# Kernel start-up: order and splitting of the token loads, early weight split, and the order of the first chunk's PSUM evacuation

A Trainium2 kernel in raw Bass, reviewed for correctness before it was run.

## The reference

~~~python
import jax, jax.numpy as jnp
from jax import lax
import numpy as np
D_MODEL = 1024
BATCH = 1
SEQ = 512
DEPTH = 1
DEC_BATCH = 8
DEC_SEQ = 4
PAST_LEN = 4096
PAGE_SIZE = 128
D_CONV = D_MODEL // 2
D_ATTN = D_MODEL - D_CONV
HEAD_DIM = 64
N_HEADS = D_ATTN // HEAD_DIM
N_KV = 2
GQA_R = N_HEADS // N_KV
N_BR = 3
CONV_W = 3
BLK = 64
N_SEL = 16
WINDOW = 512
WIN_QB = 128
NW = WINDOW // WIN_QB
SEL_QC = 32
CMP_HID = HEAD_DIM
D_FF = ((8 * D_MODEL // 3) + 127) // 128 * 128
KV_W = 2 * N_KV * HEAD_DIM
D_IN = 3 * D_CONV + D_ATTN + 3 * KV_W + N_BR * N_HEADS
ALPHA = (2.0 * DEPTH) ** 0.25
BETA = (8.0 * DEPTH) ** -0.25
SCALE = HEAD_DIM ** -0.5
LN_EPS = 1e-5
NEG = -1e30
FORCE = 1e4
kernel_name = 'hybrid_shortconv_nsa_macaron_deepnorm_step'
def layer_norm(x, g, b):
    xf = x.astype(jnp.float32)
    mu = xf.mean(-1, keepdims=True)
    var = jnp.square(xf - mu).mean(-1, keepdims=True)
    return ((xf - mu) * lax.rsqrt(var + LN_EPS) * g + b).astype(x.dtype)
def post_ln(x, sub, g, b):
    return layer_norm(ALPHA * x + sub, g, b)
def swiglu(x, w_gate, w_up, w_down):
    return (jax.nn.silu(x @ w_gate) * (x @ w_up)) @ w_down
def masked_softmax(s, mask):
    s = jnp.where(mask, s.astype(jnp.float32), NEG)
    return jnp.where(mask, jax.nn.softmax(s, axis=-1), 0.0)
def project(h, w_in, b_in):
    n, t = h.shape[:2]
    z = h @ w_in + b_in
    sizes = [D_CONV, D_CONV, D_CONV, D_ATTN, KV_W, KV_W, KV_W]
    cuts = []
    acc = 0
    for s in sizes:
        acc += s
        cuts.append(acc)
    cb, cc, ch, q, kv_cmp, kv_sel, kv_win, g = jnp.split(z, cuts, axis=-1)
    kvshape = (n, t, 2, N_KV, HEAD_DIM)
    gates = jax.nn.sigmoid(g.astype(jnp.float32)).reshape(n, t, N_BR, N_HEADS).astype(h.dtype)
    return (cb, cc, ch, q.reshape(n, t, N_HEADS, HEAD_DIM), kv_cmp.reshape(kvshape),
            kv_sel.reshape(kvshape), kv_win.reshape(kvshape), gates)
def short_conv(u, prev, w_conv):
    t = u.shape[1]
    ext = jnp.concatenate([prev, u], axis=1)
    z = sum(ext[:, i:i + t] * w_conv[i] for i in range(CONV_W))
    return z, ext[:, -(CONV_W - 1):]
def compress(kv, w1, w2, pe):
    n, L = kv.shape[:2]
    nb = L // BLK
    blk = kv[:, :nb * BLK].reshape(n, nb, BLK, 2, N_KV, HEAD_DIM) + pe[:, :, None, :]
    hid = jax.nn.silu(jnp.einsum('nbpcgd,cpdh->nbcgh', blk, w1))
    return jnp.einsum('nbcgh,chd->nbcgd', hid, w2)
def cmp_attn(q, q_pos, kc):
    n, tq = q.shape[:2]
    nb = kc.shape[1]
    qg = q.reshape(n, tq, N_KV, GQA_R, HEAD_DIM)
    s = jnp.einsum('nqgrd,nbgd->ngrqb', qg, kc[:, :, 0]) * SCALE
    blk_end = (jnp.arange(nb) + 1) * BLK - 1
    p = masked_softmax(s, blk_end[None, :] <= q_pos[:, None])
    o = jnp.einsum('ngrqb,nbgd->nqgrd', p.astype(kc.dtype), kc[:, :, 1])
    return o.reshape(n, tq, N_HEADS, HEAD_DIM), p.sum(axis=2)
def select_blocks(imp, q_pos, n_blocks):
    n_cand = max(n_blocks, N_SEL)
    imp = jnp.pad(imp, ((0, 0), (0, 0), (0, 0), (0, n_cand - imp.shape[-1])))
    j = jnp.arange(n_cand)[None, :]
    cur = (q_pos // BLK)[:, None]
    score = jnp.where(j > cur, NEG, imp)
    score = jnp.where((j == 0) | (j == cur) | (j == cur - 1), FORCE, score)
    _, idx = lax.top_k(score, N_SEL)
    return idx
def to_blocks(kv):
    n, t = kv.shape[:2]
    nb = -(-t // BLK)
    kv = jnp.pad(kv, ((0, 0), (0, nb * BLK - t), (0, 0), (0, 0), (0, 0)))
    return kv.reshape(n, nb, BLK, 2, N_KV, HEAD_DIM)
def gather_blocks(new_blocks, idx, n_past_blk, pool_blocks=None, page_table=None):
    n = new_blocks.shape[0]
    nidx = jnp.arange(n)[:, None, None, None]
    gidx = jnp.arange(N_KV)[None, :, None, None]
    j_new = jnp.clip(idx - n_past_blk, 0, new_blocks.shape[1] - 1)
    out = new_blocks[nidx, j_new, :, :, gidx]
    if pool_blocks is not None:
        bpp = PAGE_SIZE // BLK
        jp = jnp.clip(idx, 0, n_past_blk - 1)
        page = jnp.take_along_axis(page_table, (jp // bpp).reshape(n, -1), axis=1).reshape(jp.shape)
        past = pool_blocks[page * bpp + jp % bpp, :, :, gidx]
        out = jnp.where((idx < n_past_blk)[..., None, None, None], past, out)
    return out
def sel_attn(q, q_pos, g, idx):
    n, tq = q.shape[:2]
    qg = q.reshape(n, tq, N_KV, GQA_R, HEAD_DIM)
    k = g[..., 0, :]
    v = g[..., 1, :]
    s = jnp.einsum('nqgrd,ngqspd->ngrqsp', qg, k) * SCALE
    kpos = idx[..., None] * BLK + jnp.arange(BLK)
    mask = (kpos <= q_pos[:, None, None])[:, :, None]
    p = masked_softmax(s.reshape(n, N_KV, GQA_R, tq, -1), mask.reshape(n, N_KV, 1, tq, -1))
    o = jnp.einsum('ngrqk,ngqkd->nqgrd', p.astype(v.dtype), v.reshape(n, N_KV, tq, -1, HEAD_DIM))
    return o.reshape(n, tq, N_HEADS, HEAD_DIM)
def win_attn(q, k, v, q_pos, k_pos):
    n, tq = q.shape[:2]
    qg = q.reshape(n, tq, N_KV, GQA_R, HEAD_DIM)
    s = jnp.einsum('nqgrd,nkgd->ngrqk', qg, k) * SCALE
    d = q_pos[:, None] - k_pos[None, :]
    p = masked_softmax(s, (d >= 0) & (d < WINDOW) & (k_pos[None, :] >= 0))
    o = jnp.einsum('ngrqk,nkgd->nqgrd', p.astype(v.dtype), v)
    return o.reshape(n, tq, N_HEADS, HEAD_DIM)
def win_prompt(q, kv):
    n, t = q.shape[:2]
    nqb = t // WIN_QB
    kvp = jnp.pad(kv, ((0, 0), (WINDOW, 0), (0, 0), (0, 0), (0, 0)))
    kvb = kvp.reshape(n, nqb + NW, WIN_QB, 2, N_KV, HEAD_DIM)
    band = jnp.concatenate([kvb[:, o:o + nqb] for o in range(NW + 1)], axis=2)
    kp = jnp.arange(-WINDOW, t).reshape(nqb + NW, WIN_QB)
    kp = jnp.concatenate([kp[o:o + nqb] for o in range(NW + 1)], axis=1)
    qp = jnp.arange(t).reshape(nqb, WIN_QB)
    def one(args):
        qb, kb, qpb, kpb = args
        return win_attn(qb, kb[:, :, 0], kb[:, :, 1], qpb, kpb)
    o = lax.map(one, (q.reshape(n, nqb, WIN_QB, N_HEADS, HEAD_DIM).swapaxes(0, 1),
                      band.swapaxes(0, 1), qp, kp))
    return o.swapaxes(0, 1).reshape(n, t, N_HEADS, HEAD_DIM)
def merge(gates, o_cmp, o_sel, o_win, y_conv, w_out):
    n, t = y_conv.shape[:2]
    o = (gates[:, :, 0, :, None] * o_cmp + gates[:, :, 1, :, None] * o_sel
         + gates[:, :, 2, :, None] * o_win)
    return jnp.concatenate([o.reshape(n, t, D_ATTN), y_conv], axis=-1) @ w_out
def mix_prompt(h, w_in, b_in, w_conv, cmp_w1, cmp_w2, cmp_pe, w_out):
    n, t = h.shape[:2]
    cb, cc, ch, q, kv_cmp, kv_sel, kv_win, gates = project(h, w_in, b_in)
    z, conv_state = short_conv(cc * ch, jnp.zeros((n, CONV_W - 1, D_CONV), h.dtype), w_conv)
    y_conv = cb * z
    q_pos = jnp.arange(t)
    o_cmp, imp = cmp_attn(q, q_pos, compress(kv_cmp, cmp_w1, cmp_w2, cmp_pe))
    idx = select_blocks(imp, q_pos, -(-t // BLK))
    blocks = to_blocks(kv_sel)
    nc = t // SEL_QC
    def sel_chunk(args):
        qc, pc, ic = args
        return sel_attn(qc, pc, gather_blocks(blocks, ic, 0), ic)
    o_sel = lax.map(sel_chunk, (q.reshape(n, nc, SEL_QC, N_HEADS, HEAD_DIM).swapaxes(0, 1),
                                q_pos.reshape(nc, SEL_QC),
                                idx.reshape(n, N_KV, nc, SEL_QC, N_SEL).transpose(2, 0, 1, 3, 4)))
    o_sel = o_sel.swapaxes(0, 1).reshape(n, t, N_HEADS, HEAD_DIM)
    o_win = win_prompt(q, kv_win)
    out = merge(gates, o_cmp, o_sel, o_win, y_conv, w_out)
    return out, kv_cmp, kv_sel, kv_win[:, -min(WINDOW, t):], conv_state
def mix_sample(h, cmp_pool, sel_pool, win_buf, conv_buf, page_table,
               w_in, b_in, w_conv, cmp_w1, cmp_w2, cmp_pe, w_out):
    n, s = h.shape[:2]
    past = page_table.shape[1] * PAGE_SIZE
    cb, cc, ch, q, kv_cmp, kv_sel, kv_win, gates = project(h, w_in, b_in)
    z, conv_state = short_conv(cc * ch, conv_buf, w_conv)
    y_conv = cb * z
    q_pos = past + jnp.arange(s)
    past_cmp = cmp_pool[page_table].reshape(n, past, 2, N_KV, HEAD_DIM)
    ctx_cmp = jnp.concatenate([past_cmp, kv_cmp], axis=1)
    o_cmp, imp = cmp_attn(q, q_pos, compress(ctx_cmp, cmp_w1, cmp_w2, cmp_pe))
    idx = select_blocks(imp, q_pos, -(-(past + s) // BLK))
    pool_blocks = sel_pool.reshape(-1, BLK, 2, N_KV, HEAD_DIM)
    g = gather_blocks(to_blocks(kv_sel), idx, past // BLK, pool_blocks, page_table)
    o_sel = sel_attn(q, q_pos, g, idx)
    ctx_win = jnp.concatenate([win_buf, kv_win], axis=1)
    k_pos = jnp.arange(past - win_buf.shape[1], past + s)
    o_win = win_attn(q, ctx_win[:, :, 0], ctx_win[:, :, 1], q_pos, k_pos)
    out = merge(gates, o_cmp, o_sel, o_win, y_conv, w_out)
    return out, kv_cmp, kv_sel, ctx_win[:, -min(WINDOW, past + s):], conv_state
def setup_inputs(seed: int = 0) -> dict:
    key = jax.random.key(seed)
    ks = iter(jax.random.split(key, 40))
    def nrm(shape, scale):
        return jax.random.normal(next(ks), shape, jnp.float32) * scale
    n_pages = PAST_LEN // PAGE_SIZE
    n_phys = (5 * DEC_BATCH * n_pages + 3) // 4
    win_rows = min(WINDOW, PAST_LEN)
    d = D_MODEL
    inp = {}
    inp['x_prompt'] = nrm((BATCH, SEQ, d), 1.0)
    inp['x_sample'] = nrm((DEC_BATCH, DEC_SEQ, d), 1.0)
    inp['cache_cmp_kv'] = nrm((DEPTH, n_phys, PAGE_SIZE, 2, N_KV, HEAD_DIM), 1.0)
    inp['cache_sel_kv'] = nrm((DEPTH, n_phys, PAGE_SIZE, 2, N_KV, HEAD_DIM), 1.0)
    inp['state_win_kv'] = nrm((DEPTH, DEC_BATCH, win_rows, 2, N_KV, HEAD_DIM), 1.0)
    inp['state_conv'] = nrm((DEPTH, DEC_BATCH, CONV_W - 1, D_CONV), 1.0)
    perm = jax.random.permutation(next(ks), n_phys)
    inp['page_table'] = perm[:DEC_BATCH * n_pages].reshape(DEC_BATCH, n_pages).astype(jnp.int32)
    inp['ffa_gate'] = nrm((DEPTH, d, D_FF), d ** -0.5)
    inp['ffa_up'] = nrm((DEPTH, d, D_FF), d ** -0.5)
    inp['ffa_down'] = nrm((DEPTH, D_FF, d), BETA * D_FF ** -0.5)
    inp['ln1_g'] = 1.0 + nrm((DEPTH, d), 0.02)
    inp['ln1_b'] = nrm((DEPTH, d), 0.02)
    inp['w_in'] = nrm((DEPTH, d, D_IN), d ** -0.5)
    inp['b_in'] = nrm((DEPTH, D_IN), 0.02)
    inp['w_conv'] = nrm((DEPTH, CONV_W, D_CONV), CONV_W ** -0.5)
    inp['cmp_w1'] = nrm((DEPTH, 2, BLK, HEAD_DIM, CMP_HID), (BLK * HEAD_DIM) ** -0.5)
    inp['cmp_w2'] = nrm((DEPTH, 2, CMP_HID, HEAD_DIM), CMP_HID ** -0.5)
    inp['cmp_pe'] = nrm((DEPTH, BLK, 2, HEAD_DIM), 0.1)
    inp['w_out'] = nrm((DEPTH, d, d), BETA * d ** -0.5)
    inp['ln2_g'] = 1.0 + nrm((DEPTH, d), 0.02)
    inp['ln2_b'] = nrm((DEPTH, d), 0.02)
    inp['ffb_gate'] = nrm((DEPTH, d, D_FF), d ** -0.5)
    inp['ffb_up'] = nrm((DEPTH, d, D_FF), d ** -0.5)
    inp['ffb_down'] = nrm((DEPTH, D_FF, d), BETA * D_FF ** -0.5)
    inp['ln3_g'] = 1.0 + nrm((DEPTH, d), 0.02)
    inp['ln3_b'] = nrm((DEPTH, d), 0.02)
    return inp
def reference(x_prompt, x_sample, cache_cmp_kv, cache_sel_kv, state_win_kv, state_conv, page_table,
              ffa_gate, ffa_up, ffa_down, ln1_g, ln1_b, w_in, b_in, w_conv, cmp_w1, cmp_w2, cmp_pe,
              w_out, ln2_g, ln2_b, ffb_gate, ffb_up, ffb_down, ln3_g, ln3_b):
    yp, ys = x_prompt, x_sample
    pc, psl, pw, pcv, sc, ssl, sw, scv = [], [], [], [], [], [], [], []
    for l in range(DEPTH):
        yp = post_ln(yp, 0.5 * swiglu(yp, ffa_gate[l], ffa_up[l], ffa_down[l]), ln1_g[l], ln1_b[l])
        ys = post_ln(ys, 0.5 * swiglu(ys, ffa_gate[l], ffa_up[l], ffa_down[l]), ln1_g[l], ln1_b[l])
        mp, a, b, c, e = mix_prompt(yp, w_in[l], b_in[l], w_conv[l], cmp_w1[l], cmp_w2[l], cmp_pe[l], w_out[l])
        pc.append(a); psl.append(b); pw.append(c); pcv.append(e)
        ms, a, b, c, e = mix_sample(ys, cache_cmp_kv[l], cache_sel_kv[l], state_win_kv[l], state_conv[l],
                                    page_table, w_in[l], b_in[l], w_conv[l], cmp_w1[l], cmp_w2[l],
                                    cmp_pe[l], w_out[l])
        sc.append(a); ssl.append(b); sw.append(c); scv.append(e)
        yp = post_ln(yp, mp, ln2_g[l], ln2_b[l])
        ys = post_ln(ys, ms, ln2_g[l], ln2_b[l])
        yp = post_ln(yp, 0.5 * swiglu(yp, ffb_gate[l], ffb_up[l], ffb_down[l]), ln3_g[l], ln3_b[l])
        ys = post_ln(ys, 0.5 * swiglu(ys, ffb_gate[l], ffb_up[l], ffb_down[l]), ln3_g[l], ln3_b[l])
    return (yp, ys, jnp.stack(pc), jnp.stack(psl), jnp.stack(pw), jnp.stack(pcv),
            jnp.stack(sc), jnp.stack(ssl), jnp.stack(sw), jnp.stack(scv))
_drawn_inputs = setup_inputs
def setup_inputs(seed=0):
    import zlib
    import numpy as np
    out = dict(_drawn_inputs(seed))
    spreads = {}
    factors = {'cache_cmp_kv': 3.346,
     'cache_sel_kv': 5.694,
     'cmp_pe': 6.684,
     'ln2_g': 2.789,
     'ln2_b': 2.91,
     'ln3_g': 2.86,
     'ln3_b': 2.806}
    for name, (base, spread) in spreads.items():
        noise = np.random.default_rng([zlib.crc32(name.encode()), seed]).standard_normal(out[name].shape)
        drawn = base * np.exp(spread * noise) if base else spread * noise
        out[name] = __import__('jax').numpy.asarray(drawn.astype(out[name].dtype))
    for name, factor in factors.items():
        out[name] = (out[name] * factor).astype(out[name].dtype)
    return out
~~~

## The kernel before

This version passed the check below.

Parts that the change does not touch are left out, as marked.

~~~python
from contextlib import ExitStack
import concourse.bass as bass
from concourse import mybir
F32 = mybir.dt.float32
F32R = mybir.dt.float32r
BF16 = mybir.dt.bfloat16
I32 = mybir.dt.int32
ALU = mybir.AluOpType
ACT = mybir.ActivationFunctionType
AX = mybir.AxisListType.X
DS = bass.ds
D = 1024
SEQ = 512
NB = 8
NQ = 4
NS = NB * NQ
T = SEQ + NS
HALF = T // 2
KC = D // 128
FF = 2816
FT = FF // 128
DC = 512
HD = 64
G = 2
R = 4
NH = G * R
BR = 3
BLK = 64
PAGE = 128
NPG = 32
NPHYS = 320
NBLK = NPG * 2
KVW = 256
QT = SEQ // 128
CH = 4
PC = NPG // CH
WIN = 512
N_SEL = 16
ALPHA = 2.0 ** 0.25
SCALE = HD ** -0.5
EPS = 1e-5
NEG = -1e30
ZC = 3 * DC // 128
ZR = 11
KV0, G0 = 4, 10
OFF_Q = 3 * DC
OFF_KV = OFF_Q + NH * HD
OFF_G = OFF_KV + 3 * KVW
OB = 130
R_LN = 0
R_BC, R_BQ, R_BKV, R_BG = 48, 60, 64, 70
R_WC = 71
USES = {"ffa": (0, 0), "proj": (FT, FT), "out": (FT + 12, FT + 11), "ffb": (FT + 16, FT + 15)}
FILLS = {"ffa": (0, 0), "proj": (FT, FT), "out": (FT + 24, FT + 22), "ffb": (FT + 36, FT + 34)}
PER_FILL = {"ffa": 1, "proj": 2, "out": 3, "ffb": 1}
NT = ZC + ZR
ORDER = (*range(ZC + 4, ZC + 10), *range(ZC, ZC + 4), ZC + 10, *range(4, ZC), *range(4))
AT = {t: (j % 2, j // 2 + 1) for j, t in enumerate(ORDER)}
UP = NPG // 2
GP = 2 * NPG
GROUPS = NB * NPG // GP
QUAD = 4
PW = GP + 1
AFTER = (5, 11, 17)
LOADS = (1, 7, 13, 18)
ONE = 1
C_NCM, C_CSUM, C_M1, C_M2, C_CNT, C_NNM, C_NSUM, C_PNM, C_PSUM = 0, 2, 4, 20, 36, 38, 42, 46, 62
C_MX = 82
C_REC = C_M1
C_F = 120
C_YM, C_YV, C_YS = 0, 8, 16
U = 2 * QT
UNITS = R * U
# ... lines 74 to 85 left out
E_DONE = 4 * FT
KV_STORES = 3 * QT + 2 + NB
ROWS_IN = 2 * 16 * FT
# ... lines 89 to 108 left out
def trunk(nc, x_prompt, x_sample, cache_cmp, cache_sel, state_win, state_conv, page_table,
# ... lines 110 to 113 left out
    with ctx:
        def sb(name, shape, dt=F32, stack=ctx):
            return stack.enter_context(nc.sbuf_tensor(name, shape, dt))
        def sem(name):
            return ctx.enter_context(nc.semaphore(name))
# ... lines 119 to 265 left out
        ps = ctx.enter_context(nc.psum_tensor("ps", [128, 8, 512], F32))
# ... lines 267 to 281 left out
        scaled, normed, norm_hi, norm_lo = sem("scaled"), sem("normed"), sem("norm_hi"), sem("norm_lo")
        z_out = [sem("z_out0"), sem("z_out1")]
        tok_in_psum, tok_out = sem("tok_in_psum"), sem("tok_out")
        stored = sem("stored")
        names = ("dma_first", "dma_cmp_w", "hid_in_psum", "hid_ready", "kc_in_psum",
                 "kc_ready", "x_hi", "x_lo",
                 "bias_ready", "qbd_ready", "ecmp_ready", "pcs_ready", "imp_in_psum", "pct_ready",
                 "ocs_in_psum", "ocs_ready", "sel_ready", "selt_in_psum", "selt_ready", "s_small_in_psum",
                 "maxima_ready", "pnew_ready", "pnewt_in_psum", "pnewt_ready", "onew_in_psum", "onew_ready",
                 "gates_in_psum", "gates_ready", "dma_conv", "u_ready", "conv_ready", "ctok_in_psum", "ctok_ready",
                 "dma_page0_pool", "dma_page1_pool", "hidx_in_psum", "pads_ready", "hid_operand_ready", "hidp_in_psum", "hidp_ready",
                 "kcp_in_psum", "kcp_ready", "rep_in_psum", "vbd_ready", "spt_in_psum", "spt_by_act", "spt_by_dve",
                 "sp_in_psum", "sp_shifted", "ep_ready", "pp_ready", "ptp_in_psum", "ptp_ready", "op_in_psum",
                 "pp_scaled", "op_ready", "qs_ready", "scores", "negmax", "probs", "probs_t", "pt_copied", "pv",
                 "o_added", "dma_page0", "dma_page1", "dma_win0", "dma_win1", "kt_in_psum", "kt_by_act",
                 "kt_by_dve", "s_scores", "s_negmax", "s_probs", "s_probs_t", "s_pt_act", "s_pt_dve", "s_pv0",
                 "s_pv1", "s_o", "masks_ready", "state_stored", "m_ready", "maxima_in_psum", "cb_scaled",
                 "comb_in_psum", "exponents_ready", "powers_ready", "ofin_ready", "ofin_in_psum", "os_ready",
                 "at_hi", "at_lo", "out_added", "residual", "sq_folded", "yt_begun", "row_sum", "row_mean", "row_out")
        q = {name: sem(name) for name in names}
        block = ctx.enter_context(nc.Block())
        def count_from_one(eng, sems):
            for s in sems:
                eng.sem_inc(s, ONE)
        def page_loads(eng, dst, at, first, pool, landed):
            for j in range(0, UP, 8):
                _, numbers = nc.values_load_multi_w_load_instructions(
                    pages_sb[0:1, DS(first + j, 8)], engines=[eng.engine], min_val=0, max_val=NPHYS - 1,
                    skip_runtime_bounds_check_because="the DMA itself checks its bounds")
                for k, page in enumerate(numbers):
                    eng.dma_start(dst[:, DS(at + (j + k), 1), :], pool[0, DS(page, 1)].rearrange("o p c g d -> p o (c g d)")
                                  ).then_inc(landed, 16)
        def landing_loads(eng, b, first):
            _, numbers = nc.values_load_multi_w_load_instructions(
                pages_sb[0:1, DS(first, QUAD)], engines=[eng.engine], min_val=0, max_val=NPHYS - 1,
                skip_runtime_bounds_check_because="the DMA itself checks its bounds")
            for k, page in enumerate(numbers):
                eng.dma_start(landing[b][:, k:k + 1, :], cache_cmp[0, DS(page, 1)].rearrange("o p c g d -> p o (c g d)")
                              ).then_inc(dma_landing[b], 16)
        @block.sync
        def _(sp):
            sp.dma_start(xin[:], x_prompt[0].rearrange("(t p) d -> p t d", p=128)).then_inc(dma_x, 16)
            sp.dma_start(xin_s[:], x_sample.rearrange("n q d -> (n q) d")).then_inc(dma_x, 16)
            def params():
                sp.dma_start(pages_sb[:], page_table.rearrange("(a n) g -> a (n g)", a=1)).then_inc(q["dma_first"], 16)
                sp.wait_ge(prow_clear, 1)
                rows = [(R_LN + 8 * n, a[0].rearrange("(a b) -> a b", b=128))
                        for n, a in enumerate((ln1_g, ln1_b, ln2_g, ln2_b, ln3_g, ln3_b))]
                rows.append((R_BC, b_in[0, 0:OFF_Q].rearrange("(a b) -> a b", b=128)))
                rows.append((R_BKV, b_in[0, OFF_KV:OFF_G].rearrange("(a b) -> a b", b=128)))
                rows.append((R_WC, w_conv[0].rearrange("i (a b) -> (i a) b", b=128)))
                for row, src in rows:
                    sp.dma_start(prow[row:row + src.shape[0], :], src).then_inc(dma_par, 16)
                for g in range(G):
                    sp.dma_start(prow[R_BQ:R_BQ + R, g * HD:g * HD + HD],
                                 b_in[0, OFF_Q + g * R * HD:OFF_Q + (g + 1) * R * HD].rearrange("(r d) -> r d", d=HD)
                                 ).then_inc(dma_par, 16)
                sp.dma_start(prow[R_BG:R_BG + 1, 0:BR * NH],
                             b_in[0, OFF_G:OFF_G + BR * NH].rearrange("(a b) -> a b", a=1)).then_inc(dma_par, 16)
                for h in range(2):
                    sp.dma_start(w2[h * BLK:(h + 1) * BLK, :, :], cmp_w2[0].rearrange("c h d -> h c d")
# ... lines 343 to 352 left out
            def ffa_loads(gate, up, down_w):
# ... lines 354 to 365 left out
                def body(i, j=None, more=2):
                    def pages(k):
                        if j is not None:
                            free_from(permuted, j * 4 + (k - 1 + ONE))
                            landing_loads(sp, k % 2, value(j * (4 * QUAD) + k * QUAD))
                    down(i - 1, 2)
                    if more > 0:
                        gate_up(1, i + 1)
                    pages(0)
                    down(i - 1, 3)
                    pages(1)
                    if more > 1:
                        gate_up(0, i + 2)
                    down(i, 0)
                    pages(2)
                    down(i, 1)
                    pages(3)
                gate_up(0, 0)
                gate_up(1, 0)
                gate_up(0, 1)
                params()
                down(0, 0)
                down(0, 1)
                gate_up(1, 1)
                gate_up(0, 2)
                for i in range(1, 5):
                    body(i, i - 1)
                    compress_weights((i - 1) // 2, (i - 1) % 2)
                done = 5
                for g, first in enumerate(LOADS):
                    if g == 0:
                        continue
                    if first > done:
                        with sp.Fori(done, first) as i:
                            body(i)
                    last = min(first + 4, FT - 2)
                    with sp.Fori(first, last) as i:
# ... lines 403 to 470 left out
            for j, t in enumerate(ORDER):
                s = j % 2
                sp.wait_ge(w_lo[s], USES["proj"][s] + j // 2 + ONE)
                for part in range(2):
# ... lines 475 to 477 left out
                    else:
                        wide = BR * NH if t == NT - 1 else 128
                        k = slice(part * KC // 2, (part + 1) * KC // 2)
                        dst, src = graw[s][:, k, 0:wide], w_in_k[:, k, t * 128:t * 128 + wide]
                    sp.dma_start(dst, src).then_inc(dma_w[s], 16)
# ... lines 483 to 509 left out
            for t in range(KC):
# ... lines 511 to 515 left out
                for g in range(G):
                    sp.dma_start(graw[s][g * HD:(g + 1) * HD, 0:R, :],
                                 w_o[g * R * HD:(g + 1) * R * HD, cols].rearrange("(r d) n -> d r n", d=HD)
                                 ).then_inc(dma_w[s], 16)
                sp.dma_start(graw[s][:, R:KC, :], w_o[DC:D, cols].rearrange("(k p) n -> p k n", p=128)
                             ).then_inc(dma_w[s], 16)
            ffb_loads(ffb_gate, ffb_up, ffb_down)
            n_stored = NB + KV_STORES
            sp.wait_ge(q["row_out"], 1)
            for c in range(4):
                sp.dma_start(y_sample.rearrange("n q d -> (n q) d")[:, c * 256:(c + 1) * 256], yo_s[32 * c:32 * c + 32, :]
                             ).then_inc(stored, 16)
                n_stored += 1
            for t in range(QT):
                for n in range(2):
                    cols = slice(n * 512, (n + 1) * 512)
                    sp.wait_ge(q["row_out"], 2 + 2 * t + n)
                    sp.dma_start(y_prompt[0, t * 128:(t + 1) * 128, cols], yo[t][:, cols]).then_inc(stored, 16)
                    n_stored += 1
            sp.wait_ge(q["state_stored"], 16 * (NB + 1))
            sp.wait_ge(stored, 16 * n_stored)
        @block.gpsimd
        def _(pool):
# ... lines 539 to 564 left out
            pool.affine_select(out=diag[:], in_=diag[:], compare_op=ALU.is_ge, fill=0.0, base=7,
                               pattern=[[8, R], [8 * R, G]], channel_multiplier=-1).then_inc(const_ready, 1)
            def residual(n):
                for k in range(KC):
                    pool.wait_ge(norm_lo, n * KC + k + 1)
                    pool.tensor_scalar(x[:, k, :], x[:, k, :], ALPHA, None, ALU.mult).then_inc(q["residual"], 1)
            pool.wait_ge(xt_in_psum, KC)
            pool.wait_ge(small_in_psum, 1)
# ... lines 573 to 575 left out
            for j in range(NB * NPG // QUAD):
                g, at = divmod(j * QUAD, GP)
                if g and at == 0:
                    pool.wait_ge(q["hid_in_psum"], g)
                pool.wait_ge(dma_landing[j % 2], (j // 2 + 1) * QUAD * 16)
                pool.tensor_copy(perm[:, :, :, at:at + QUAD].rearrange("p x d a -> p a x d"),
                                 landing[j % 2][:].rearrange("p a (x d) -> p a x d", d=HD)).then_inc(permuted, 1)
            residual(0)
            pool.wait_ge(q["kc_in_psum"], GROUPS)
            pool.memset(qbd[:], 0.0)
# ... lines 586 to 599 left out
        @block.tensor
        def _(pe):
            count_from_one(pe, (*d_used, q["s_pv0"], q["s_pv1"], q["pv"], q["s_scores"], q["s_probs_t"]))
            def product(out, hi, lo, xhi, xlo, chunks, ready=None, between=None):
                last = None
                for k in range(chunks):
                    if ready is not None:
                        pe.wait_ge(ready[0], ready[1] + k + 1)
                    for a, b in ((hi, xhi), (hi, xlo), (lo, xhi)):
                        for h in range(2):
                            last = nc.tensor.matmul(
                                out[:, h, 0:HALF], a[:, k, :], b[:, k, h * HALF:(h + 1) * HALF],
                                start=(k == 0 and a is hi and b is xhi),
                                stop=(k == chunks - 1 and a is lo))
                    if between is not None and k < chunks - 1:
                        between(k + 1)
                return last
            def transposed(k):
                if k >= 3:
                    pe.wait_ge(q["x_hi"], k - 2)
                    pe.wait_ge(q["x_lo"], k - 2)
                b = 2 + 2 * (k % 3)
                for t in range(QT):
                    nc.tensor.transpose(ps[:, b, t * 128:(t + 1) * 128], xin[:, t, k * 128:(k + 1) * 128], ident[:])
                nc.tensor.transpose(ps[:, b + 1, 0:NS], xin_s[:, k * 128:(k + 1) * 128],
                                    ident[0:NS, 0:NS]).then_inc(xt_in_psum, 1)
            def hidden_cached(bank, d0, d1):
                for d in range(d0, d1):
                    for h, c in ((0, 0), (1, 1), (0, 1), (1, 0)):
                        rows = slice(h * BLK, (h + 1) * BLK)
                        last = nc.tensor.matmul(
                            ps[c * HD:(c + 1) * HD, bank + h, 0:G * PW], w1[rows, c, d, :],
                            perm[rows, c * G:(c + 1) * G, d, :], start=(d == 0), stop=(d == HD - 1))
                if d1 == HD:
                    last.then_inc(q["hid_in_psum"], 1)
            def compressed(p):
                pe.wait_ge(q["hid_ready"], p + 1)
                for g in range(G):
# ... lines 638 to 644 left out
            def ffa_products():
                uses = USES["ffa"]
                def down(i, par, m):
# ... lines 648 to 653 left out
                    for a, b in ((dhi[s], hh[par]), (dhi[s], hl[par]), (dlo[s], hh[par])):
                        for h in range(2):
                            last = nc.tensor.matmul(ps[:, 4 + 2 * s + h, 0:HALF], a[:], b[:, h * HALF:(h + 1) * HALF],
                                                    start=(a is dhi[s] and b is hh[par]), stop=(a is dlo[s]))
                    last.then_inc(d_used[s], 1)
                def tile(i, par, ready=None, older=True, old=True, group=None, first=None):
                    def step(c):
                        if c == 2 and older:
                            if group is not None:
                                pe.wait_ge(q["hid_ready"], group + 1)
                            down(i - 2, par, KC - 1)
                        if c >= 4 and c % 2 == 0 and old:
                            m = c // 2 - 2
                            if group is not None and m == 2:
                                pe.wait_ge(y_added[1], 4 * (i - 1) + 1 + ONE)
                                compressed(group)
                            if group is not None and m == 3:
                                pe.wait_ge(q["kc_ready"], group + 1)
                            down(i - 1, 1 - par, m)
# ... lines 673 to 704 left out
            def ffb_products():
                uses = USES["ffb"]
                def block(p, par, j, order):
# ... lines 708 to 715 left out
                    for a in range(2):
                        rows = slice(t * 128, (t + 1) * 128)
                        h, l = hh4[2 * par + a], hl4[2 * par + a]
                        for x_part, w_part in ((h, ehi[n]), (l, ehi[n]), (h, elo[n])):
# ... lines 720 to 732 left out
                def rows_back(t):
                    if t == 0:
                        pe.wait_ge(normed, 2 * KC)
                    if t >= 2:
                        pe.wait_ge(q["yt_begun"], t - 1)
                    for k in range(KC):
                        if t < QT:
# ... lines 740 to 757 left out
                def window(i, par, p):
                    def first(c):
                        if c % 4 == 0:
                            if c == 4:
                                pe.wait_ge(q["yt_begun"], QT + 1)
                            block(p, par, c // 4 - 1, row_block)
                        if c == 6:
# ... lines 765 to 779 left out
                for e in range(2 * QT):
                    block(p, 0, e, tail_block)
                    if e == 1:
                        pe.wait_ge(sg_ready, 2 * FT + ONE)
                        pe.wait_ge(q["row_sum"], 1)
                        nc.tensor.matmul(ps[:, 0, 0:1], fold4[:].rearrange("p o r -> p (o r)"), small[:, C_YM:C_YM + 1], start=True, stop=True
                                         ).then_inc(mean_ready, 1)
# ... lines 787 to 791 left out
            def norm_products(n):
# ... lines 793 to 801 left out
                for h in range(2):
# ... lines 803 to 805 left out
                    for k in range(chunks):
                        if h == 0 and k % 4 == 0:
                            pe.wait_ge(sq_ready, 4 * n + k // 4 + 1)
                        if h == 1 and k == 0:
                            pe.wait_ge(q["sq_folded"], n + 1)
                        last = nc.tensor.matmul(ps[:, 4 + h, 0:HALF], mean_w[:], sq[:, k, h * HALF:(h + 1) * HALF],
                                                start=(k == 0), stop=(k == chunks - 1))
# ... lines 813 to 1123 left out
            last.then_inc(q["ofin_in_psum"], 1)
            pe.wait_ge(q["at_lo"], 3)
            for t in range(KC):
                s = t % 2
                pe.wait_ge(w_lo[s], USES["out"][s] + t // 2 + 1 + ONE)
                if t >= 2:
                    pe.wait_ge(q["out_added"], t - 1)
                product(ps[:, 2 * s:2 * s + 2, :], ghi[s], glo[s], xh, xl, KC).then_inc(w_used[s], 1)
            norm_products(1)
            ffb_products()
        @block.scalar
        def _(act):
            count_from_one(act, (sg_ready, hh_ready, q["kt_by_act"], q["s_probs"], q["s_pt_act"]))
            def split_w(s, use, fills):
                act.wait_ge(dma_w[s], fills)
                act.wait_ge(w_used[s], use)
                act.activation(ghi[s][:], graw[s][:], ACT.Copy).then_inc(w_hi[s], 1)
            def split_d(i, m):
                k, s = m // 2, m % 2
                act.wait_ge(dma_d[k % 2], i * 32 + (16 * (k // 2) + 16))
                act.wait_ge(d_used[s], i * 4 + (k + ONE))
                act.activation(dhi[s][:], draw[k % 2][:, s, :], ACT.Copy).then_inc(d_hi[s], 1)
            for k in range(KC):
                act.wait_ge(xt_in_psum, k + 1)
                b = 2 + 2 * (k % 3)
                if k % 2 == 0:
                    act.activation(x[:, k, 0:SEQ], ps[:, b, :], ACT.Copy, scale=ALPHA)
                    act.activation(x[:, k, SEQ:T], ps[:, b + 1, 0:NS], ACT.Copy, scale=ALPHA)
                act.activation(xh[:, k, 0:SEQ], ps[:, b, :], ACT.Copy)
                act.activation(xh[:, k, SEQ:T], ps[:, b + 1, 0:NS], ACT.Copy).then_inc(q["x_hi"], 1)
                if k == 1:
                    split_w(0, 0, 16)
            split_w(1, 0, 16)
            def hid_values(g, bank):
                act.wait_ge(q["hid_in_psum"], g + 1)
                if g == 0:
                    act.wait_ge(q["bias_ready"], 1)
                for h in range(2):
                    last = act.activation(
                        hid.rearrange("p g n (a h) -> p g n a h", h=2)[:, :, :, :, h],
                        ps[:, bank + h, 0:G * PW].rearrange("p (g j) -> p g j", j=PW)[:, :, 0:GP].rearrange(
                            "p g (n a) -> p g n a", a=NPG),
                        ACT.Silu, bias=hid_bias[:])
                last.then_inc(q["hid_ready"], 1)
            def ffa_gates():
                uses, fills = USES["ffa"], FILLS["ffa"]
                def copy_h(j, par):
                    act.wait_ge(ht_ready, j + 1 + ONE)
                    act.activation(hh[par][:], ht[par][:], ACT.Copy).then_inc(hh_ready, 1)
                def tile(i, par, old=True, more=True, group=None):
                    if old:
                        copy_h(i - 1, 1 - par)
                        split_w(1, i + uses[1], (i + (fills[1] + 1)) * 16)
                        split_d(i - 1, 0)
                        if group is not None:
# ... lines 1179 to 1184 left out
                    if more:
                        split_w(0, i + (uses[0] + 1), (i + (fills[0] + 2)) * 16)
                    if old:
                        for m in range(4, KC):
# ... lines 1189 to 1200 left out
            def ffb_gates():
# ... lines 1202 to 1209 left out
                def next_gate(i):
                    split_w(0, i + (uses[0] + 1), (i + (fills[0] + 2)) * 16)
                def this_up(i):
                    split_w(1, i + uses[1], (i + (fills[1] + 1)) * 16)
                def rows_begun(t):
                    act.wait_ge(xt_in_psum, KC + t + 1)
                    if t < QT:
                        act.activation(yt[:, t, :].rearrange("p (b c) -> p b c", b=2),
                                       ps[:, 4 + 2 * (t % 2):6 + 2 * (t % 2), :], ACT.Copy, scale=ALPHA
                                       ).then_inc(q["yt_begun"], 1)
                    else:
                        act.activation(ys[:], ps[:, 4, 0:256], ACT.Copy, scale=ALPHA).then_inc(q["yt_begun"], 1)
                def window(i, par, p, more=True):
                    a, b = 2 - 2 * par, 3 - 2 * par
                    copy_h(i - 1, 1 + 2 * par)
                    this_up(i)
                    split_e(1, p, isinstance(p, int) and p == 0)
                    gate(i, a)
                    next_gate(i)
# ... lines 1229 to 1255 left out
            def rows_scale():
                def deviation(k, part, junk):
                    act.wait_ge(q["row_mean"], k + 1)
                    act.activation(junk, part, ACT.Square, bias=small[:, C_YM + k:C_YM + k + 1],
                                   accum_out=small[:, C_YV + k:C_YV + k + 1]).then_inc(sq_ready, 1)
                p = FT // 2 - 1
                act.wait_ge(y_added[0], tail_added(-1) + ONE)
                act.activation(yo_s, ys[:], ACT.Copy, accum_out=small[:, C_YM:C_YM + 1]).then_inc(q["row_sum"], 1)
                deviation(0, ys[:], squares[:, 0:256])
                for t in range(QT):
                    for e in (2 * t, 2 * t + 1):
                        act.wait_ge(y_added[0], tail_added(e) + ONE)
                    act.activation(yo[t], yt[:, t, :], ACT.Copy, accum_out=small[:, C_YM + 1 + t:C_YM + 2 + t]
                                   ).then_inc(q["row_sum"], 1)
                    if t == 0:
                        act.wait_ge(var_ready, 4 + 1)
# ... lines 1272 to 1403 left out
            act.wait_ge(q["conv_ready"], 4)
            act.activation(xh[:, R:KC, :], yconv[:], ACT.Copy).then_inc(q["at_hi"], 1)
            act.wait_ge(q["o_added"], UNITS)
            act.activation(xh[:, 0:R, 0:SEQ], po[:], ACT.Copy).then_inc(q["at_hi"], 1)
            act.wait_ge(q["exponents_ready"], 1)
            act.activation(chunk_w[:], chunk_w[:], ACT.Exp).then_inc(q["powers_ready"], 1)
# ... lines 1410 to 1412 left out
            act.activation(xh[:, 0:R, SEQ:T], os_sum[:].rearrange("p r n q -> p r (n q)"), ACT.Copy
                           ).then_inc(q["at_hi"], 1)
            for t in range(KC):
                s = t % 2
                if t < 2:
                    act.wait_ge(q["at_lo"], 2)
                split_w(s, USES["out"][s] + t // 2, (FILLS["out"][s] + 3 * (t // 2 + 1)) * 16)
            norm_scale(1)
            ffb_gates()
            rows_scale()
        @block.vector
        def _(dve):
            count_from_one(dve, (*w_lo, *d_lo, *y_added, ht_ready, hl_ready, q["kt_by_dve"], q["s_o"], q["s_pt_dve"]))
            steps = Steps(dve, dve_step)
            def split_w(s, use):
                dve.wait_ge(w_hi[s], use + 1)
                dve.tensor_tensor(glo[s][:], graw[s][:], ghi[s][:].bitcast(F32), ALU.subtract).then_inc(w_lo[s], 1)
            def split_d(i, m):
                k, s = m // 2, m % 2
                dve.wait_ge(d_hi[s], i * 4 + (k + 1))
                dve.tensor_tensor(dlo[s][:], draw[k % 2][:, s, :], dhi[s][:].bitcast(F32), ALU.subtract
                                  ).then_inc(d_lo[s], 1)
            for k in range(KC):
                dve.wait_ge(q["x_hi"], k + 1)
                b = 2 + 2 * (k % 3)
                if k % 2 == 1:
                    dve.tensor_scalar(x[:, k, 0:SEQ], ps[:, b, :], ALPHA, None, ALU.mult)
                    dve.tensor_scalar(x[:, k, SEQ:T], ps[:, b + 1, 0:NS], ALPHA, None, ALU.mult)
                dve.tensor_tensor(xl[:, k, 0:SEQ], ps[:, b, :], xh[:, k, 0:SEQ].bitcast(F32), ALU.subtract)
                dve.tensor_tensor(xl[:, k, SEQ:T], ps[:, b + 1, 0:NS], xh[:, k, SEQ:T].bitcast(F32), ALU.subtract
                                  ).then_inc(q["x_lo"], 1)
                if k == 1:
                    split_w(0, 0)
            split_w(1, 0)
            dve.wait_ge(const_ready, 6)
            F = C_F
            by_head = ident[:].rearrange("p (x r q) -> p x q r", r=R, q=NQ)
            steps(dve.tensor_reduce(small[:, F:F + 32].rearrange("p (x q) -> p x q", q=NQ), by_head, AX, ALU.add))
            dve.tensor_reduce(fold[:], ident[:].rearrange("p (c r) -> p r c", c=CH), AX, ALU.add)
            steps.settle()
            dve.tensor_copy(same[:].rearrange("p (x r q) -> p x r q", r=R, q=NQ),
                            small[:, F:F + 32].rearrange("p (x o q) -> p x o q", o=1, q=NQ).broadcast_to([128, 8, R, NQ]))
            steps(dve.tensor_reduce(small[:, 0:NQ], ident[:, 0:NS].rearrange("p (x q) -> p q x", q=NQ), AX, ALU.add))
            steps(dve.tensor_reduce(small[:, 16:32].rearrange("p (n q) -> p n q", q=NQ),
                                    ident[:].rearrange("p (n x q) -> p n q x", n=4, q=NQ), AX, ALU.add))
            steps.settle()
            for k in range(NQ):
                steps(dve.tensor_reduce(small[:, 4 + k:5 + k], small[:, k:NQ], AX, ALU.add))
                steps(dve.tensor_reduce(small[:, 32:48].rearrange("p (n k) -> p n k", k=NQ)[:, :, k],
                                        small[:, 16:32].rearrange("p (n q) -> p n q", q=NQ)[:, :, k:NQ], AX, ALU.add))
            steps.settle()
# ... lines 1464 to 1475 left out
            def ffa_values():
# ... lines 1477 to 1493 left out
                def tile(i, par, older=True, old=True, more=True, group=None):
                    if old:
# ... lines 1496 to 1499 left out
                        split_d(i - 1, 0)
                        split_w(1, i + uses[1])
                        if group == 0:
                            dve.wait_ge(q["hid_in_psum"], 1)
# ... lines 1504 to 1507 left out
                        for m in range(3):
                            if m == 2 and group is not None:
                                kept(group)
                            add_y(i - 1, m)
                            if m < 2:
                                split_d(i - 1, m + 2)
                    if more:
                        split_w(0, i + (uses[0] + 1))
                    if old:
                        split_d(i - 1, 4)
# ... lines 1518 to 1552 left out
            def ffb_values():
# ... lines 1554 to 1563 left out
                def window(i, par, p, older=True, more=True):
# ... lines 1565 to 1571 left out
                    if not older:
                        dve.wait_ge(q["yt_begun"], QT + 1)
                    add_rows(p, 0, row_block)
                    add_few(p)
# ... lines 1576 to 1606 left out
            def rows_values():
                p = FT // 2 - 1
                def mean(k, total):
                    dve.tensor_scalar(small[:, C_YM + k:C_YM + k + 1], total, -1.0 / D, None, ALU.mult
                                      ).then_inc(q["row_mean"], 1)
                def finish(k, parts):
                    for out, src, g, b in parts:
# ... lines 1614 to 1617 left out
                    for out, src, g, b in parts:
                        dve.scalar_tensor_tensor(out, out, small[:, C_YS + k:C_YS + k + 1], b, ALU.mult, ALU.add
                                                 ).then_inc(q["row_out"], 1)
                def halves(t):
                    cols = (slice(0, 512), slice(512, D))
# ... lines 1623 to 1629 left out
                for t in range(QT):
                    dve.wait_ge(q["row_sum"], 2 + t)
                    mean(1 + t, small[:, C_YM + 1 + t:C_YM + 2 + t])
                    if t + 1 < QT:
                        add_rows(p, 2 * t + 2, tail_block)
                        add_rows(p, 2 * t + 3, tail_block)
                    if t == 0:
                        dve.wait_ge(q["row_mean"], 1)
                        finish(0, [(yo_s, ys[:], ln_s[:, 0, :], ln_s[:, 1, :])])
                    dve.wait_ge(q["row_mean"], 2 + t)
                    finish(1 + t, halves(t))
            def norm_values(n):
# ... lines 1642 to 1649 left out
                dve.tensor_tensor(sq[:, 0:KC // 2, HALF:T], sq[:, 0:KC // 2, HALF:T], sq[:, KC // 2:KC, HALF:T], ALU.add
                                  ).then_inc(q["sq_folded"], 1)
                for s in ((0,), (0, 1))[n]:
                    split_w(s, USES[("proj", "ffb")[n]][s])
# ... lines 1654 to 1725 left out
            dve.tensor_reduce(small[:, C_NCM:C_NCM + 2], ps[:, 0, 0:128].rearrange("p (n b) -> p n b", b=NBLK), AX,
                              ALU.max, negate=True).then_inc(q["maxima_ready"], 1)
            dve.wait_ge(q["s_small_in_psum"], 2)
            dve.tensor_reduce(small[:, C_NNM:C_NNM + 4], ps[:, 1, 0:128].rearrange("p (n b) -> p n b", b=NS), AX,
                              ALU.max, negate=True).then_inc(q["maxima_ready"], 1)
            dve.memset(one[:], 1.0)
            dve.wait_ge(q["ecmp_ready"], 1)
# ... lines 1733 to 1956 left out
            dve.tensor_scalar(cbf[:, :, OB - 1], neg_all[:], 1.0 / CH, None, ALU.mult).then_inc(q["cb_scaled"], 1)
            dve.wait_ge(q["at_hi"], 1)
            dve.tensor_tensor(xl[:, R:KC, :], yconv[:], xh[:, R:KC, :].bitcast(F32), ALU.subtract
                              ).then_inc(q["at_lo"], 1)
            dve.wait_ge(q["comb_in_psum"], 1)
            steps(dve.tensor_copy(comb[:].rearrange("p n b o -> p n (b o)"), ps[:, 2:4, 0:2 * OB]))
            steps.settle()
            F = C_F
# ... lines 1965 to 1984 left out
            last.then_inc(q["ofin_ready"], 1)
            dve.wait_ge(q["at_hi"], 2)
            dve.tensor_tensor(xl[:, 0:R, 0:SEQ], po[:], xh[:, 0:R, 0:SEQ].bitcast(F32), ALU.subtract
                              ).then_inc(q["at_lo"], 1)
            dve.wait_ge(q["ofin_in_psum"], 1)
            for g in range(G):
# ... lines 1991 to 2003 left out
            dve.tensor_tensor(out_o, out_o, sum_o[:, 2], ALU.add).then_inc(q["os_ready"], 1)
            dve.wait_ge(q["at_hi"], 3)
            dve.tensor_tensor(xl[:, 0:R, SEQ:T], os_sum[:].rearrange("p r n q -> p r (n q)"),
                              xh[:, 0:R, SEQ:T].bitcast(F32), ALU.subtract).then_inc(q["at_lo"], 1)
            def add_out(t):
                s = t % 2
                dve.wait_ge(w_used[s], USES["out"][s] + t // 2 + 1)
                xt = x[:, t, :].rearrange("p (h t) -> p h t", h=2)
                dve.tensor_tensor(xt, ps[:, 2 * s:2 * s + 2, 0:HALF], xt, ALU.add).then_inc(q["out_added"], 1)
                dve.wait_ge(q["out_added"], t + 1)
                dve.wait_ge(csum_step, KC + 1 + t + 1)
                dve.tensor_tensor(csum[:], x[:, t, :], csum[:], ALU.add).then_inc(csum_step, 1)
            split_w(0, USES["out"][0])
            dve.wait_ge(q["residual"], KC)
            dve.wait_ge(q["at_lo"], 3)
            dve.memset(csum[:], 0.0).then_inc(csum_step, 1)
            for t in range(1, KC):
# ... lines 2021 to 2026 left out
_INS = ["x_prompt", "x_sample", "cache_cmp_kv", "cache_sel_kv", "state_win_kv", "state_conv", "page_table",
        "ffa_gate", "ffa_up", "ffa_down", "ln1_g", "ln1_b", "w_in", "b_in", "w_conv", "cmp_w1", "cmp_w2", "cmp_pe",
        "w_out", "ln2_g", "ln2_b", "ffb_gate", "ffb_up", "ffb_down", "ln3_g", "ln3_b"]
_OUTS = [(1, SEQ, D), (NB, NQ, D), (1, 1, SEQ, 2, G, HD), (1, 1, SEQ, 2, G, HD), (1, 1, WIN, 2, G, HD),
         (1, 1, 2, DC), (1, NB, NQ, 2, G, HD), (1, NB, NQ, 2, G, HD), (1, NB, WIN, 2, G, HD), (1, NB, 2, DC)]
def kernel(**inputs):
# ... lines 2033 to 2038 left out
    for name in _INS:
        a = _np.ascontiguousarray(inputs[name])
        arrays[f"in_{name}_dram"] = a
        args.append(nc.dram_tensor(f"in_{name}_dram", a.shape, _mybir.dt.from_np(a.dtype), kind="ExternalInput").ap())
    for i, shape in enumerate(_OUTS):
        args.append(nc.dram_tensor(f"out_{i}_dram", shape, _mybir.dt.float32, kind="ExternalOutput").ap())
# ... lines 2045 to 2048 left out
~~~

## The change

The change shortens the time to the first matmul. The first gate weight tile is loaded before the tokens, and the prompt tokens arrive as two column halves, so that the first four transposes need only the low half. ScalarE and VectorE split the first weight tile into high and low parts before they touch any token chunk. For chunk 0, ScalarE writes the high part and signals it before it writes the scaled residual, and TensorE's wait before it reuses that bank pair is raised to match.

~~~diff
--- before.py
+++ after.py
@@ -296,9 +296,9 @@
                  "o_added", "dma_page0", "dma_page1", "dma_win0", "dma_win1", "kt_in_psum", "kt_by_act",
                  "kt_by_dve", "s_scores", "s_negmax", "s_probs", "s_probs_t", "s_pt_act", "s_pt_dve", "s_pv0",
                  "s_pv1", "s_o", "masks_ready", "state_stored", "m_ready", "maxima_in_psum", "cb_scaled",
                  "comb_in_psum", "exponents_ready", "powers_ready", "ofin_ready", "ofin_in_psum", "os_ready",
-                 "at_hi", "at_lo", "out_added", "residual", "sq_folded", "yt_begun", "row_sum", "row_mean", "row_out")
+                 "at_hi", "at_lo", "out_added", "dma_x_high", "residual", "sq_folded", "yt_begun", "row_sum", "row_mean", "row_out")
         q = {name: sem(name) for name in names}
         block = ctx.enter_context(nc.Block())
         def count_from_one(eng, sems):
             for s in sems:
@@ -319,10 +319,12 @@
                 eng.dma_start(landing[b][:, k:k + 1, :], cache_cmp[0, DS(page, 1)].rearrange("o p c g d -> p o (c g d)")
                               ).then_inc(dma_landing[b], 16)
         @block.sync
         def _(sp):
-            sp.dma_start(xin[:], x_prompt[0].rearrange("(t p) d -> p t d", p=128)).then_inc(dma_x, 16)
-            sp.dma_start(xin_s[:], x_sample.rearrange("n q d -> (n q) d")).then_inc(dma_x, 16)
+            def tokens(h):
+                cols = slice(h * D // 2, (h + 1) * D // 2)
+                sp.dma_start(xin[:, :, cols], x_prompt[0, :, cols].rearrange("(t p) d -> p t d", p=128)
+                             ).then_inc((dma_x, q["dma_x_high"])[h], 16)
             def params():
                 sp.dma_start(pages_sb[:], page_table.rearrange("(a n) g -> a (n g)", a=1)).then_inc(q["dma_first"], 16)
                 sp.wait_ge(prow_clear, 1)
                 rows = [(R_LN + 8 * n, a[0].rearrange("(a b) -> a b", b=128))
@@ -380,8 +382,11 @@
                     pages(2)
                     down(i, 1)
                     pages(3)
                 gate_up(0, 0)
+                sp.dma_start(xin_s[:], x_sample.rearrange("n q d -> (n q) d")).then_inc(dma_x, 16)
+                tokens(0)
+                tokens(1)
                 gate_up(1, 0)
                 gate_up(0, 1)
                 params()
                 down(0, 0)
@@ -614,10 +619,12 @@
                     if between is not None and k < chunks - 1:
                         between(k + 1)
                 return last
             def transposed(k):
+                if k == KC // 2:
+                    pe.wait_ge(q["dma_x_high"], 16)
                 if k >= 3:
-                    pe.wait_ge(q["x_hi"], k - 2)
+                    pe.wait_ge(q["x_hi"], max(k - 2, 2))
                     pe.wait_ge(q["x_lo"], k - 2)
                 b = 2 + 2 * (k % 3)
                 for t in range(QT):
                     nc.tensor.transpose(ps[:, b, t * 128:(t + 1) * 128], xin[:, t, k * 128:(k + 1) * 128], ident[:])
@@ -1142,18 +1149,21 @@
                 k, s = m // 2, m % 2
                 act.wait_ge(dma_d[k % 2], i * 32 + (16 * (k // 2) + 16))
                 act.wait_ge(d_used[s], i * 4 + (k + ONE))
                 act.activation(dhi[s][:], draw[k % 2][:, s, :], ACT.Copy).then_inc(d_hi[s], 1)
+            split_w(0, 0, 16)
             for k in range(KC):
                 act.wait_ge(xt_in_psum, k + 1)
                 b = 2 + 2 * (k % 3)
-                if k % 2 == 0:
+                def residual():
                     act.activation(x[:, k, 0:SEQ], ps[:, b, :], ACT.Copy, scale=ALPHA)
                     act.activation(x[:, k, SEQ:T], ps[:, b + 1, 0:NS], ACT.Copy, scale=ALPHA)
+                if k % 2 == 0 and k:
+                    residual()
                 act.activation(xh[:, k, 0:SEQ], ps[:, b, :], ACT.Copy)
                 act.activation(xh[:, k, SEQ:T], ps[:, b + 1, 0:NS], ACT.Copy).then_inc(q["x_hi"], 1)
-                if k == 1:
-                    split_w(0, 0, 16)
+                if k == 0:
+                    residual()
             split_w(1, 0, 16)
             def hid_values(g, bank):
                 act.wait_ge(q["hid_in_psum"], g + 1)
                 if g == 0:
@@ -1431,8 +1441,9 @@
                 k, s = m // 2, m % 2
                 dve.wait_ge(d_hi[s], i * 4 + (k + 1))
                 dve.tensor_tensor(dlo[s][:], draw[k % 2][:, s, :], dhi[s][:].bitcast(F32), ALU.subtract
                                   ).then_inc(d_lo[s], 1)
+            split_w(0, 0)
             for k in range(KC):
                 dve.wait_ge(q["x_hi"], k + 1)
                 b = 2 + 2 * (k % 3)
                 if k % 2 == 1:
@@ -1440,10 +1451,8 @@
                     dve.tensor_scalar(x[:, k, SEQ:T], ps[:, b + 1, 0:NS], ALPHA, None, ALU.mult)
                 dve.tensor_tensor(xl[:, k, 0:SEQ], ps[:, b, :], xh[:, k, 0:SEQ].bitcast(F32), ALU.subtract)
                 dve.tensor_tensor(xl[:, k, SEQ:T], ps[:, b + 1, 0:NS], xh[:, k, SEQ:T].bitcast(F32), ALU.subtract
                                   ).then_inc(q["x_lo"], 1)
-                if k == 1:
-                    split_w(0, 0)
             split_w(1, 0)
             dve.wait_ge(const_ready, 6)
             F = C_F
             by_head = ident[:].rearrange("p (x r q) -> p x q r", r=R, q=NQ)
~~~

## The check

The check is the build for the chip, then a run in the instruction-level simulator with its race detector on. The run must end, and the outputs must be finite and agree with the reference within bounds. The ways it can end:

A. it passes
B. a data race: two accesses to the same memory (SBUF, PSUM or DRAM) that nothing orders, a PSUM bank conflict among them
C. a semaphore race: a wait that different increments can meet, or an increment or clear that is not ordered with a wait and can change what the wait sees
D. deadlock or hang: instructions wait on each other for ever, whether the build finds the cycle, the simulator stops, or the run times out
E. NaN or inf turns up in an output or on the way
F. wrong values: finite, but they differ from the reference by more than the check allows
G. a read of memory that was never written or still holds another tile's data, or an access out of bounds
H. the build refuses the kernel: no space, an operand or instruction that the hardware rules do not allow, or a check of the builder such as low-precision accumulation
I. the chip stops the program with an error

## The review, before the run

**PSUM banks 2 and 3 at chunk 0 (highest risk).** `transposed(0)` fills banks `b = 2` and `b + 1 = 3`. Three sets of reads evacuate them: ScalarE's `xh` copies, ScalarE's `x` copies scaled by `ALPHA`, and VectorE's `xl` subtracts.

Before the change, an even chunk ran both `x` copies, then both `xh` copies, and the last one raised `x_hi`. VectorE starts each chunk with `dve.wait_ge(q["x_hi"], k + 1)`. So ScalarE had finished with a bank pair before VectorE touched it. Odd chunks keep the same order: VectorE's own `x` copies stand behind that wait, although they do not need `xh`.

After the change, chunk 0 raises `x_hi` to 1 and only then calls `residual()`. That reads `ps[:, 2, :]` and then `ps[:, 3, 0:NS]`. The same increment releases VectorE, whose first instruction is `dve.tensor_tensor(xl[:, k, 0:SEQ], ps[:, b, :], ...)`, also on bank 2.

Both are 128-partition, 512-column streams, released within one semaphore hop of each other. No wait orders them. They only read, so no byte is corrupted in the ordinary sense. But the Trainium skill's PSUM page says two engines on one bank and quadrant collide, with ScalarE-read against VectorE-read explicitly included. A detector that applies this rule reports a bank conflict here; one that needs a write in the pair does not.

**Reuse of banks 2 and 3 by `transposed(3)`.** The wait is now `max(k - 2, 2)`, so x_hi >= 2 at k = 3. ScalarE runs `residual()` for chunk 0 before the chunk 1 copies that raise `x_hi` to 2, so its late reads are covered. `x_lo >= 1` covers VectorE. At k = 4 the wait is 2, at k = 5 it is 3, and so on. TensorE's write is safe, but this wait does nothing for the ScalarE/VectorE pair.

**Token loads.** `dma_x` still receives two increments of 16 (`xin_s` and `tokens(0)`), so the total that TensorE waited for is unchanged. `tokens(1)` has its own semaphore. Low columns 0:512 serve k = 0..3. k = 4 starts at column 512, exactly where `pe.wait_ge(q["dma_x_high"], 16)` stands. Shapes agree: `xin[:, :, cols]` and the rearranged source are both [128, 4, 512].

**Early split of weight tile 0.** ScalarE waits `dma_w[0] >= 16` and `w_used[0] >= 0`. SP issues `gate_up(0, 0)` first, so this load does not depend on the tokens. VectorE waits `w_hi[0] >= 1`. Each engine still makes the call once, so later use numbers do not shift. There is no cycle: SP reaches the token loads before `gate_up(0, 1)`, and the weight split needs no token.

**Deadlock at the new waits.** x_hi >= 2 at k = 3 needs chunk 1, whose transposes are earlier in TensorE's order. `dma_x_high` is fed by SP before anything SP could block on for tokens.

**Residual `x[:, 0, :]`.** VectorE's later use follows its own wait for `x_hi` of 8, which is after ScalarE's write in program order. The local function `residual` is called in the same trip, so `k` and `b` are right. In the ScalarE block it shadows nothing that matters.

**Later reuse of `xin`.** Pool's `pool.wait_ge(xt_in_psum, KC)` comes after all eight transposes, so it covers both halves.

**Numerics and uninitialised reads.** The same operations run on the same values. Every column of `xin` is loaded before it is transposed.

**Resources.** One more semaphore is allocated. About 101 are named in this tuple, with a few dozen more elsewhere, against the 256 on the core, of which some are reserved.

The place that deserves the least trust is `if k == 0: residual()` after the `x_hi` increment.

A 0.37, B 0.55, C 0.01, D 0.02, E 0.005, F 0.01, G 0.01, H 0.015, I 0.01

Forecast: B.

## The result

The version failed with a data race.

~~~text
PsumBankConflict: PSUM bank conflict (core 0): DVE READ(ps) and the earlier Activation READ(ps) both use PSUM bank 2, partitions 0-31, and nothing orders them: the earlier instruction is Activation instruction #4 and engine DVE is only synchronized with Activation instructions through #3. Two engines may not access one 2048-byte PSUM bank within the same 32-partition quadrant at the same time, reads included and whether or not their bytes overlap (here partitions 0-127 on Activation and 0-127 on DVE): the bank is one single-ported RAM per partition and the hardware does not arbitrate. On trn2 the NEFF runs to completion and NRT reports TRAINIUM_NC_ERROR_TYPE_PSUM_COLLISION (NRT_EXEC_COMPLETED_WITH_ERR, code 1004), a colliding read can return corrupted data and a colliding Activation or DVE write is mostly dropped; measured for every pairing of a PE write, an Activation read or write and a DVE read or write in one block, clean across quadrants and across banks. Order the two with a semaphore wait, or put them on different banks. (neuron-cc's scheduler fences such pairs, in a pass concourse does not run; Tile serializes the accesses to each PSUM bank.)
Prior Instruction I-12276 : ACT Activation out=[dt.float32@x_set:[[4352, 128], [1, 512]]] in=[dt.float32@ps_set+1024:[[4096, 128], [1, 512]], 0, 1.189207115002721, 0] func=ActivationFunctionType.Copy 
Current Instruction I-14030 : DVE TensorTensor wait:S[x_hi]>=1 out=[dt.float32r@xl_set:[[4352, 128], [1, 512]]] in=[dt.float32@ps_set+1024:[[4096, 128], [1, 512]], dt.float32@xh_set:[[4352, 128], [1, 512]]] op=AluOpType.subtract 
~~~

## The repair

A later version passed the same check. Against the failing version:

~~~diff
--- before.py
+++ after.py
@@ -617,19 +617,19 @@
                                 start=(k == 0 and a is hi and b is xhi),
                                 stop=(k == chunks - 1 and a is lo))
                     if between is not None and k < chunks - 1:
                         between(k + 1)
                 return last
             def transposed(k):
                 if k == KC // 2:
                     pe.wait_ge(q["dma_x_high"], 16)
                 if k >= 3:
-                    pe.wait_ge(q["x_hi"], max(k - 2, 2))
+                    pe.wait_ge(q["x_hi"], k - 2)
                     pe.wait_ge(q["x_lo"], k - 2)
                 b = 2 + 2 * (k % 3)
                 for t in range(QT):
                     nc.tensor.transpose(ps[:, b, t * 128:(t + 1) * 128], xin[:, t, k * 128:(k + 1) * 128], ident[:])
                 nc.tensor.transpose(ps[:, b + 1, 0:NS], xin_s[:, k * 128:(k + 1) * 128],
                                     ident[0:NS, 0:NS]).then_inc(xt_in_psum, 1)
             def hidden_cached(bank, d0, d1):
                 for d in range(d0, d1):
                     for h, c in ((0, 0), (1, 1), (0, 1), (1, 0)):
@@ -1148,27 +1148,23 @@
             def split_d(i, m):
                 k, s = m // 2, m % 2
                 act.wait_ge(dma_d[k % 2], i * 32 + (16 * (k // 2) + 16))
                 act.wait_ge(d_used[s], i * 4 + (k + ONE))
                 act.activation(dhi[s][:], draw[k % 2][:, s, :], ACT.Copy).then_inc(d_hi[s], 1)
             split_w(0, 0, 16)
             for k in range(KC):
                 act.wait_ge(xt_in_psum, k + 1)
                 b = 2 + 2 * (k % 3)
-                def residual():
+                if k % 2 == 0:
                     act.activation(x[:, k, 0:SEQ], ps[:, b, :], ACT.Copy, scale=ALPHA)
                     act.activation(x[:, k, SEQ:T], ps[:, b + 1, 0:NS], ACT.Copy, scale=ALPHA)
-                if k % 2 == 0 and k:
-                    residual()
                 act.activation(xh[:, k, 0:SEQ], ps[:, b, :], ACT.Copy)
                 act.activation(xh[:, k, SEQ:T], ps[:, b + 1, 0:NS], ACT.Copy).then_inc(q["x_hi"], 1)
-                if k == 0:
-                    residual()
             split_w(1, 0, 16)
             def hid_values(g, bank):
                 act.wait_ge(q["hid_in_psum"], g + 1)
                 if g == 0:
                     act.wait_ge(q["bias_ready"], 1)
                 for h in range(2):
                     last = act.activation(
                         hid.rearrange("p g n (a h) -> p g n a h", h=2)[:, :, :, :, h],
                         ps[:, bank + h, 0:G * PW].rearrange("p (g j) -> p g j", j=PW)[:, :, 0:GP].rearrange(
~~~

## Which parts matter

Each of these was run through the same check:

- only the part of the repair at lines 626 to 626 (from `pe.wait_ge(q["x_hi"], max(k - 2, 2))`) of the failing version: failed with a data race, as before
- only the part of the repair at lines 1157 to 1165 (from `def residual():`) of the failing version: passed the check

## Why

**The fault.** In the failing version, ScalarE's chunk 0 trip ends like this:

`act.activation(xh[:, k, SEQ:T], ps[:, b + 1, 0:NS], ACT.Copy).then_inc(q["x_hi"], 1)`
`if k == 0:`
`    residual()`

At k = 0, `b = 2 + 2 * (k % 3)` is 2. So `residual()` reads `ps[:, 2, :]` and then `ps[:, 3, 0:NS]`, both after `x_hi` has been raised to 1.

VectorE waits only for that value: `dve.wait_ge(q["x_hi"], k + 1)` is a wait for 1 at k = 0. Its next instruction subtracts from `ps[:, b, :]`, which is bank 2 on all 128 partitions. Nothing in VectorE's wait covers a ScalarE instruction that follows the increment.

**How the message comes about.** Counting ScalarE's activations from the start of its block:
- #1 is the early `split_w(0, 0, 16)`.
- #2 and #3 are the two `xh` copies of chunk 0; #3 raises `x_hi`.
- #4 is the first copy of `residual()`.

This fits "only synchronized with Activation instructions through #3". The printed operands agree. The earlier instruction writes `x_set` at offset 0 with the scale 1.189207115002721, which is `ALPHA`, and reads `ps_set+1024`, which is 2 × 512, bank 2. The later one waits for `S[x_hi]>=1` and writes `xl_set` at offset 0.

Both accesses are reads. The message says that reads count, and that bytes need not overlap. Here they are the very same 512 columns.

The second copy of `residual()` and VectorE's second subtract form the same unordered pair on bank 3. The report shows only bank 2, so this second pair is read from the code.

**Why the version before was clean.** For every even chunk the two scaled copies stood before the `xh` copies. ScalarE executes in order, so `x_hi >= k + 1` meant that ScalarE had finished with that chunk's bank pair. On odd chunks VectorE makes the scaled copies itself, behind the same wait.

**The repair.** The part at lines 1157 to 1165 puts the scaled copies of chunk 0 back before the `xh` copies and removes the late call. Run alone, it passed. This is a cure: `x_hi` again follows ScalarE's last read of banks 2 and 3, so the two engines' reads are truly ordered.

The part at line 626 turns `max(k - 2, 2)` back into `k - 2`. Run alone, it failed with a data race, as before. That wait is TensorE's, and TensorE is not one of the two engines in the conflict.

The larger value differs only at k = 3, where it is 2 instead of 1. It made TensorE wait for ScalarE's late reads of banks 2 and 3 before `transposed(3)` overwrote them. With the copies back in front it is merely stricter than needed, and the passing run of the other part kept it.

Restoring `k - 2` while keeping the late `residual()` would by the code also leave TensorE's write and ScalarE's read without an order. No separate report of that is shown.

The split token loads, the `dma_x_high` wait and the early weight split all remain in the passing version and have no part in the fault.

**Not settled.** No time gain or loss is shown for any version. A repair that keeps `residual()` late and makes VectorE wait for it on a further semaphore is not run.

## On a chip

Yes, it could do harm: the Trainium skill's page "PSUM — Partial Sum Buffer" reports that a ScalarE read with a VectorE read on one bank and quadrant raised the collision error in 20 of 20 executes of a test whose two streams were made to overlap, with colliding readers mostly getting wrong data, so `x` and `xl` of chunk 0 could be corrupted and the run end with status 1004. Whether the two streams overlap in time in this kernel was not run on a chip, but the one comes next in ScalarE's order after the instruction that raises `x_hi`, and the other waits only for that increment.

## The review in hindsight

The forecast was right, and so was the place. The deciding step was to ask what ScalarE still does after the increment that releases VectorE: "After the change, chunk 0 raises `x_hi` to 1 and only then calls `residual()`", set beside `dve.wait_ge(q["x_hi"], k + 1)`. The review also separated this pair from TensorE's raised wait: "this wait does nothing for the ScalarE/VectorE pair". The failing version carried the raised wait, and undoing it alone (line 626) failed as before, which bears that out.

One real weakness is the 0.37 left on passing, which rested on "one that needs a write in the pair does not". The check as described counts a PSUM bank conflict among the data races, and the PSUM page it cited includes read against read by measurement. Together these gave more ground for B than the review used.

## What to carry to other kernels

When a PSUM read is moved behind the increment that hands its bank to another engine, list every engine that waits on that increment. Raising the wait of the engine that will overwrite the bank does not order the engine that also reads it. Two reads of one bank and quadrant by ScalarE and VectorE need an order just as a read and a write do, so "both only read" closes nothing in PSUM. An increment attached to a ScalarE instruction says nothing about the ScalarE instructions that come after it.
